# A change to a kernel

A Trainium2 kernel in raw Bass. Each change is traced through the code before it is run; then its result is given, and at the end why.

## The inputs

From the reference program:

~~~python
D_MODEL = 1024
BATCH = 1
SEQ = 1024
DEPTH = 1
N_META = 16
WINDOW = 128
BLOCK = 128
PREFIX = BLOCK
PAD_FRONT = PREFIX - N_META
ATT_HEADS = 8
ATT_KV_HEADS = 2
ATT_HEAD_DIM = 64
ATT_GROUP = ATT_HEADS // ATT_KV_HEADS
ATT_Q = ATT_HEADS * ATT_HEAD_DIM
ATT_KV = ATT_KV_HEADS * ATT_HEAD_DIM
DN_HEADS = 4
DN_HEAD_DIM = 128
DN_W = DN_HEADS * DN_HEAD_DIM
DN_CHUNK = 64
CONV_WIDTH = 4
D_FF = -(-8 * D_MODEL // (3 * 256)) * 256
RMS_EPS = 1e-6
IN_SIZES = (ATT_Q, ATT_KV, ATT_KV, DN_W, DN_W, DN_W, DN_W, DN_HEADS, DN_HEADS, D_MODEL, D_MODEL)
IN_WIDTH = ATT_Q + 2 * ATT_KV + 4 * DN_W + 2 * DN_HEADS + 2 * D_MODEL
kernel_name = "hybrid_swa_sink_gated_deltanet_parallel"
_drawn_inputs = setup_inputs
def setup_inputs(seed: int = 0) -> dict:
    key = jax.random.key(seed)
    ks = jax.random.split(key, 20)
    f32 = jnp.float32
    nrm = lambda k, shape, scale: jax.random.normal(k, shape, f32) * scale
    gain = lambda k, shape: 1.0 + 0.02 * jax.random.normal(k, shape, f32)
    dt = jnp.exp(jax.random.uniform(ks[5], (DEPTH, DN_HEADS), f32, jnp.log(1e-3), jnp.log(1e-1)))
    return {
        "x": nrm(ks[0], (BATCH, SEQ, D_MODEL), 1.0),
        "meta_tokens": nrm(ks[1], (N_META, D_MODEL), 1.0),
        "w_in": nrm(ks[2], (DEPTH, D_MODEL, IN_WIDTH), D_MODEL ** -0.5),
        "b_in": nrm(ks[3], (DEPTH, IN_WIDTH), 0.02),
        "conv_w": nrm(ks[4], (DEPTH, CONV_WIDTH, 3 * DN_W), CONV_WIDTH ** -0.5),
        "a_log": jnp.log(jax.random.uniform(ks[6], (DEPTH, DN_HEADS), f32, 1.0, 16.0)),
        "dt_bias": dt + jnp.log(-jnp.expm1(-dt)),
        "dn_norm_w": gain(ks[7], (DEPTH, DN_HEAD_DIM)),
        "att_sinks": nrm(ks[8], (DEPTH, ATT_HEADS), 1.0),
        "w_att_out": nrm(ks[9], (DEPTH, ATT_Q, D_MODEL), ATT_Q ** -0.5),
        "w_dn_out": nrm(ks[10], (DEPTH, DN_W, D_MODEL), DN_W ** -0.5),
        "w_out": nrm(ks[11], (DEPTH, D_MODEL, D_MODEL), D_MODEL ** -0.5),
        "norm_mix_pre": gain(ks[12], (DEPTH, D_MODEL)),
        "norm_mix_post": gain(ks[13], (DEPTH, D_MODEL)),
        "norm_ffn_pre": gain(ks[14], (DEPTH, D_MODEL)),
        "norm_ffn_post": gain(ks[15], (DEPTH, D_MODEL)),
        "w_ffn_in": nrm(ks[16], (DEPTH, D_MODEL, 2 * D_FF), D_MODEL ** -0.5),
        "w_ffn_out": nrm(ks[17], (DEPTH, D_FF, D_MODEL), D_FF ** -0.5),
    }
def setup_inputs(seed=0):
    import zlib
    import numpy as np
    out = dict(_drawn_inputs(seed))
    spreads = {}
    factors = {'dn_norm_w': 3.496,
     'att_sinks': 8.0,
     'norm_mix_post': 3.344,
     'norm_ffn_pre': 3.471,
     'norm_ffn_post': 4.973}
    for name, (base, spread) in spreads.items():
        noise = np.random.default_rng([zlib.crc32(name.encode()), seed]).standard_normal(out[name].shape)
        drawn = base * np.exp(spread * noise) if base else spread * noise
        out[name] = __import__('jax').numpy.asarray(drawn.astype(out[name].dtype))
    for name, factor in factors.items():
        out[name] = (out[name] * factor).astype(out[name].dtype)
    return out
~~~

## The kernel

This version passes the check below. Parts that the changes do not touch are left out, as marked.

~~~python
import concourse.bass as bass
from concourse import mybir
import numpy as np
F32 = mybir.dt.float32
F32R = mybir.dt.float32r
ACT = mybir.ActivationFunctionType
ALU = mybir.AluOpType
AX = mybir.AxisListType
P = 128
D = 1024
KT = D // P
TOK = 1024
NT = TOK // P
META = 16
LW = META + TOK
HALF = 512
# ... lines 17 to 20 left out
HD = 64
GRP = 4
Q0, K0, V0, DN0, DZ0, DAB0, G0 = 0, 512, 640, 768, 2304, 2816, 2824
N_KV, N_Q, N_DN, N_DZ, N_G, N_MERGE, N_OUT, N_FF = 0, 2, 6, 18, 22, 38, 46, 54
FF_GROUPS = [8, 8, 6]
R_BIAS, R_BG, R_PRE, R_POST, R_FPRE, R_FPOST, R_DNW, R_CONV = 0, 22, 38, 46, 54, 62, 70, 71
# ... lines 27 to 47 left out
def filled(op, c):
# ... lines 49 to 54 left out
    done = len(ops_in(0, lane)) + len(ops_in(1, lane))
# ... lines 56 to 58 left out
def build(nc, x, meta, w_in, b_in, conv_w, a_log, dt_bias, dn_norm_w, att_sinks, w_att, w_dn, w_out,
# ... lines 60 to 72 left out
    def region(start, size):
        cur = [start]
        def take(name, shape, dt=F32):
            n = 4 * int(np.prod(shape[1:]))
            t = at(name, shape, dt, cur[0])
            cur[0] += (n + 31) // 32 * 32
            assert cur[0] <= start + size, (name, cur[0] - start, size)
            return t
        return take
    raw = keep("w_raw", [P, 2, KT, P])
    whi = keep("w_hi", [P, 2, KT, P], F32R)
    wlo = keep("w_lo", [P, 2, KT, P], F32R)
    ident = keep("ident", [P, P])
    upper = keep("upper_ones", [P, P])
    ones = keep("ones", [P, P])
# ... lines 88 to 92 left out
    params = keep("params", [P, P])
# ... lines 94 to 109 left out
    R0 = top[0]
    R1 = R0 + 2 * KT * LW * 4
    R2 = R1 + 65536
# ... lines 113 to 115 left out
    take = region(R0, R1 - R0)
    h_hi = take("h_hi", [P, KT, LW], F32R)
    h_lo = take("h_lo", [P, KT, LW], F32R)
    take = region(R1, R2 - R1)
# ... lines 120 to 130 left out
    take = region(R2, R3 - R2)
# ... lines 132 to 135 left out
    take = region(R3, end - R3)
    xsq = take("x_square", [P, 2, D])
    take = region(R2 - 4 * NT * D, 4 * NT * D)
    xin = take("x_in", [P, NT, D])
    take = region(R2, R3 - R2)
# ... lines 141 to 143 left out
    take = region(R3, end - R3)
    sqc = take("qk_squares", [P, 2, LW])
    take = region(R0, R1 - R0)
# ... lines 147 to 155 left out
    take = region(R3, end - R3)
    buf.update({k: take("b_" + k, [P, DH, P]) for k in ("TT1", "attT1", "vb1", "kd1")})
    take = region(R2, R3 - R2)
    ya = take("y_att", [P, GRP, TOK])
    yd = take("y_dn", [P, DH, TOK])
    take = region(R0, R1 - R0)
    y_hi = take("y_hi", [P, KT, TOK], F32R)
    y_lo = take("y_lo", [P, KT, TOK], F32R)
    take = region(R1, R2 - R1)
    m_hi = take("m_hi", [P, KT, TOK], F32R)
    m_lo = take("m_lo", [P, KT, TOK], F32R)
    take = region(R2, R3 - R2)
    gin = take("gates_in", [P, 2, 2, TOK])
    mt = take("merge_parts", [P, 2, TOK])
# ... lines 170 to 184 stand in the diff
    facc = take("ffn_sum", [P, KT, TOK])
# ... lines 186 to 192 stand in the diff
    AS, APB = 0, 2
    def sem(name):
        return nc.alloc_semaphore(name)
    raw_in = [sem("raw_in0"), sem("raw_in1")]
    w_hi, w_lo = sem("w_hi"), sem("w_lo")
    mm_done = sem("mm_done")
    evac = [sem("evac0"), sem("evac1")]
    x_in = [sem("x_in0"), sem("x_in1")]
    x_sum, x_rs, x_nrm, x_tr, x_wt, x_hi, x_lo = (sem("x_sum"), sem("x_rs"), sem("x_nrm"), sem("x_tr"), sem("x_wt"),
                                                  sem("x_hi"), sem("x_lo"))
    par_in, par_tr, par_ok, wd_in, wd_h, wd_l = (sem("par_in"), sem("par_tr"), sem("par_ok"), sem("wd_in"),
                                                 sem("wd_h"), sem("wd_l"))
    consts, bc_in = sem("consts"), sem("bc_in")
    conv_in, conv_ok, silu_ok = sem("conv_in"), sem("conv_ok"), sem("silu_ok")
    dz_ok, gz_ok = sem("dz_ok"), sem("gz_ok")
    stored = [sem("stored0"), sem("stored1")]
    dab_mm, dab_add, dab_act, dab_g, cum_mm, cols_ok = (sem("dab_mm"), sem("dab_add"), sem("dab_act"), sem("dab_g"),
                                                        sem("cum_mm"), sem("cols_ok"))
    full = [sem("lane0_full"), sem("lane1_full"), sem("lane2_full")]
    free = [sem("lane0_read"), sem("lane1_read"), sem("lane2_read")]
    s_full, s_free, p_full, p_free = sem("score_full"), sem("score_read"), sem("probT_full"), sem("probT_read")
    qkv_in = [sem("qkv_in0"), sem("qkv_in1")]
    qk_sq, qk_sum, norm_ok, col_ok = sem("qk_sq"), sem("qk_sum"), sem("norm_ok"), sem("col_ok")
    sq_ok, rr_ok, a1_ok, a2_ok, dt_ok, dl_ok, dlb_ok, de_ok, m1_ok, w1_ok, dn_ok = (
        sem("sq_ok"), sem("rr_ok"), sem("a1_ok"), sem("a2_ok"), sem("dt_ok"), sem("dl_ok"), sem("dlb_ok"),
        sem("de_ok"), sem("m1_ok"), sem("w1_ok"), sem("dn_ok"))
    o_ok, osq_ok, ored_ok, of_ok, on_ok = sem("o_ok"), sem("osq_ok"), sem("ored_ok"), sem("of_ok"), sem("on_ok")
    win_ok, sc_ok, nm_ok, ex_ok, rec_ok, pr_ok = (sem("win_ok"), sem("sc_ok"), sem("nm_ok"), sem("ex_ok"),
                                                  sem("rec_ok"), sem("pr_ok"))
# ... lines 222 to 235 stand in the diff
        if isinstance(value, int) and value <= 0:
            return
        eng.wait_ge(s, value)
    def settle(eng):
        eng.wait_ge(consts, 1)
    def steps(eng, first, last, body, peel=0):
        for n in range(first, first + peel):
            body(n, n // 2, n % 2)
        s = first + peel
        if s == last:
            return
        assert (last - s) % 2 == 0
        if last - s == 2:
            for n in (s, s + 1):
                body(n, n // 2, n % 2)
            return
        with eng.Fori(0, (last - s) // 2) as i:
            for u in (0, 1):
                body(i * 2 + (s + u), i + (s + u) // 2, (s + u) % 2)
# ... lines 255 to 259 left out
    def delta_bank(op):
        return ps[:, 5 + lane_of(op), :].rearrange("p (h c) -> p h c", h=DH)
    def banks(b, n=2):
        return ps[:, b:b + n, :].rearrange("p a b -> p (a b)")
    def split_hi(n1, m1, u1):
        wait(nc.scalar, raw_in[u1], (m1 + 1) * 48)
        wait(nc.scalar, mm_done, n1 - 1)
        nc.scalar.activation(whi[:, u1], raw[:, u1], ACT.Copy).then_inc(w_hi, 1)
    def split_lo(n1, m1, u1):
        wait(nc.vector, w_hi, n1 + 1)
# ... lines 270 to 289 stand in the diff
    @block.sync
    def _(sp):
        sp.dma_start(xmeta[:], meta).then_inc(x_in[0], 16)
        sp.dma_start(xin[:, 0, :], x[0:P, :]).then_inc(x_in[1], 16)
        bq = b_in[Q0:Q0 + 512].rearrange("(g j c) -> g j c", g=2, c=HD)
        sp.dma_start(prow[0:GRP, 0:HD], bq[0]).then_inc(par_in, 16)
        sp.dma_start(prow[0:GRP, HD:P], bq[1]).then_inc(par_in, 16)
        for dst, cnt, src in ((GRP, 18, b_in[K0:DAB0]), (R_BG, 16, b_in[G0:G0 + 2048]), (R_PRE, 8, n_pre),
                              (R_POST, 8, n_post), (R_FPRE, 8, f_pre), (R_FPOST, 8, f_post), (R_DNW, 1, dn_norm_w),
                              (R_CONV, 48, conv_w.rearrange("k c -> (k c)"))):
            sp.dma_start(prow[dst:dst + cnt, :], src.rearrange("(t p) -> t p", p=P)).then_inc(par_in, 16)
        def load(n, m, u, pieces):
            wait(sp, w_lo, n - 1)
            for dst, src in pieces:
                sp.dma_start(dst, src).then_inc(raw_in[u], 48 // len(pieces))
# ... lines 305 to 308 left out
        def q_w2(n, m, u):
            j = n - N_Q
            wait(sp, w_lo, n - 1)
# ... lines 312 to 319 left out
        def merge_w(n, m, u):
            wait(sp, w_lo, n - 1)
            c = (n - N_MERGE) * P
            for g in range(2):
                src = w_att[g * GRP * HD:(g + 1) * GRP * HD, bass.ds(c, P)].rearrange("(j p) c -> p j c", p=HD)
                sp.dma_start(raw[g * HD:(g + 1) * HD, u, 0:4, :], src).then_inc(raw_in[u], 16)
# ... lines 326 to 329 left out
        def x_load(t, m, u):
            sp.wait_ge(x_in[u], m * 16)
            sp.dma_start(xin[:, bass.ds(t - 1, 1), :].rearrange("p a c -> p (a c)"),
                         x[bass.ds((t - 1) * P, P), :]).then_inc(x_in[u], 16)
# ... lines 334 to 336 left out
        for dst, src in ((dab_b, b_in[DAB0:DAB0 + 8]), (dtb, dt_bias), (alog, a_log), (sink, att_sinks)):
            sp.dma_start(dst[:], src.rearrange("(a c) -> a c", a=1).to_broadcast([P, src.shape[0]])).then_inc(bc_in, 16)
# ... lines 339 to 343 left out
        def store_qkv(j, parity):
            sp.wait_ge(silu_ok, j + 1)
            sp.dma_start(qkv_d[bass.ds(j, 1)].rearrange("a p c -> p (a c)"), cs[:, parity, :]).then_inc(stored[parity], 16)
# ... lines 347 to 369 left out
        sp.wait_ge(mm_done, N_MERGE)
# ... lines 371 to 373 left out
        def chunk_load(c, m, u):
            if isinstance(c, int) and c == 2:
                sp.wait_ge(full[lane_of("dS")], filled("dS", 0))
            elif not (isinstance(c, int) and c == 1):
                wait(sp, full[lane_of("P1")], filled("P1", c - 2))
# ... lines 379 to 399 left out
        sp.wait_ge(mm_done, N_OUT)
        sp.dma_start(xtok[:], x.rearrange("(t p) d -> p t d", p=P)).then_inc(xt_in, 16)
        steps(sp, N_OUT + 2, N_FF, out_w)
        def ffn_weights(n0, s0, sz):
# ... lines 404 to 406 left out
            def out_w2(n, m, u):
                load(n, m, u, [(raw[:, u, 0:sz, :],
                                w_fo[s0 * P:(s0 + sz) * P, bass.ds((n - n0 - 2 * sz) * P, P)]
                                .rearrange("(k p) c -> p k c", p=P))])
            return in_w, out_w2
        n0 = N_FF
        for gi, sz in enumerate(FF_GROUPS):
            in_w, out_w2 = ffn_weights(n0, sum(FF_GROUPS[:gi]), sz)
            if gi == 0:
                in_w(n0, n0 // 2, 0)
                in_w(n0 + 1, n0 // 2, 1)
                sp.wait_ge(x2_ok, KT)
                sp.dma_start(x2_d.rearrange("t p c -> p t c"), oT[:]).then_inc(x2_st, 16)
                steps(sp, n0 + 2, n0 + 2 * sz, in_w)
            else:
                steps(sp, n0, n0 + 2 * sz, in_w)
            steps(sp, n0 + 2 * sz, n0 + 2 * sz + KT, out_w2)
            n0 += 2 * sz + KT
# ... lines 425 to 436 stand in the diff
        g.memset(ones[:], 1.0)
        g.memset(half[:], -0.5)
        g.memset(small[:, 4:5], 1.0 / D)
        g.memset(band[:], 0.0)
        g.memset(mask_up[:], 0.0)
        g.memset(mask_low[:], 0.0)
        g.memset(ident[:], 0.0)
        g.memset(upper[:], 1.0)
        g.memset(blocks16[:], 1.0)
# ... lines 446 to 449 left out
        g.affine_select(out=ident[:], in_=ident[:], compare_op=ALU.not_equal, fill=1.0, base=0,
                        pattern=[[-1, P]], channel_multiplier=1).then_inc(consts, 1)
        g.affine_select(out=upper[:], in_=upper[:], compare_op=ALU.is_ge, fill=0.0, base=0,
# ... lines 453 to 463 left out
        g.affine_select(out=band[:, META:META + P], in_=band[:, META:META + P], compare_op=ALU.is_gt, fill=NEG,
                        base=0, pattern=[[1, P]], channel_multiplier=-1)
        g.affine_select(out=band[:, META + P:], in_=band[:, META + P:], compare_op=ALU.is_ge, fill=NEG,
                        base=0, pattern=[[-1, P]], channel_multiplier=1)
# ... lines 468 to 481 left out
        def x_low(t, u, c, w=P):
            pool.wait_ge(x_hi, t + 1)
            g.tensor_tensor(h_lo[:, :, bass.ds(c, w)], xw[:, u, 0:KT * w].rearrange("p (k c) -> p k c", k=KT),
                            h_hi[:, :, bass.ds(c, w)].bitcast(F32), ALU.subtract).then_inc(x_lo, 1)
# ... lines 486 to 499 left out
        def qk_square(j, m, u):
# ... lines 501 to 503 left out
            g.tensor_tensor(sqc[:, u, :], cs[:, u, :], cs[:, u, :], ALU.mult).then_inc(qk_sq, 1)
        steps(pool, 0, 2 * DH, qk_square, peel=2)
        pool.wait_ge(dz_ok, DH)
        g.tensor_scalar(gz[:], gz[:], params[:, R_DNW:R_DNW + 1], None, ALU.mult).then_inc(gz_ok, 1)
# ... lines 508 to 528 left out
        def lower(c, L=P):
            pool.wait_ge(dn_ok, c + 1)
            g.tensor_tensor(buf["En"][0:L, :, 0:L], buf["t1"][0:L, :, 0:L], buf["Dn"][0:L, :, 0:L],
                            ALU.subtract).then_inc(de_ok, 1)
        def plus_one(dst, src, c, signal, L=P):
            pool.wait_ge(free[lane_of(src)], filled(src, c))
            g.tensor_tensor(buf[dst][0:L, :, 0:L], buf[src][0:L, :, 0:L],
                            ident[0:L, 0:L].unsqueeze(1).to_broadcast([L, DH, L]), ALU.add).then_inc(signal, 1)
        def out_norm(c, u):
# ... lines 538 to 546 left out
            g.tensor_tensor(buf["on"][:], buf["op"][:], OF.unsqueeze(2).to_broadcast([P, DH, P]),
                            ALU.mult).then_inc(on_ok, 1)
        def windows(c, u, first=False):
# ... lines 550 to 553 left out
            g.tensor_copy(qblk[:, u], aq[:, :, bass.ds((c - 1) * P, P)]).then_inc(win_ok, 1)
        def probs(c, i):
            pool.wait_ge(rec_ok, (c - 1) * 4 + (i + 1))
            pb = prob[:, i % 2]
            g.tensor_tensor(pb, pb, small[:, 56 + 2 * (i % 2):58 + 2 * (i % 2)].unsqueeze(2)
                            .to_broadcast([P, 2, META + 2 * P]), ALU.mult).then_inc(pr_ok, 1)
# ... lines 560 to 581 left out
                plus_one("M1", "DnT", 0, m1_ok, META)
        pool.wait_ge(s_free, 1)
        pool.wait_ge(p_free, 1)
        for u in range(2):
            g.tensor_copy(kwin[:, u, 0:META], ak[:, P - META:P])
        windows(1, 1, True)
        mixer_steps(pool, mixer, last_scan)
        def merge_add(n, m, u):
            pool.wait_ge(evac[u], m + 1)
# ... lines 591 to 614 stand in the diff
            def hidden_lo(j, m, u, done=done, n0=n0):
                pool.wait_ge(u_h, j + (done + 1))
                g.tensor_tensor(u_lo[:, bass.ds(j, 1), :].rearrange("p a c -> p (a c)"), up[:],
                                u_hi[:, bass.ds(j, 1), :].rearrange("p a c -> p (a c)").bitcast(F32),
                                ALU.subtract).then_inc(u_l, 1)
# ... lines 620 to 626 stand in the diff
        a = nc.scalar
        def x_square(t, m, u):
            act.wait_ge(x_in[u], (m + 1) * 16)
            if not (isinstance(t, int) and t < 2):
                act.wait_ge(x_rs, t - 1)
            if isinstance(t, int) and t == 0:
                src, w = xmeta[:], META
            else:
                src, w = xin[:, bass.ds(t - 1, 1), :].rearrange("p a c -> p (a c)"), P
            settle(act)
            a.activation(xsq[0:w, u, :], src, ACT.Square, accum_out=small[0:w, u:u + 1]).then_inc(x_sum, 1)
        def x_high(t, u, c, w=P):
            act.wait_ge(x_wt, t + 1)
            settle(act)
            a.activation(h_hi[:, :, bass.ds(c, w)], xw[:, u, 0:KT * w].rearrange("p (k c) -> p k c", k=KT),
                         ACT.Copy).then_inc(x_hi, 1)
# ... lines 643 to 655 left out
        a.activation(wd_hi[:], wd_raw[:], ACT.Copy).then_inc(wd_h, 1)
        def bias(base, j):
            return params[:, bass.ds(j + base, 1)]
        def kv_out(n, m, u):
            split_hi(*after(n, m, u))
            act.wait_ge(mm_done, n + 1)
            dst = (ak, av)[n]
            a.activation(dst[:, P:], banks(4 * u), ACT.Identity, bias=params[:, GRP + n:GRP + n + 1])
            a.activation(dst[:, P - META:P], ps[:, 4 * u + 2, 0:META], ACT.Identity,
                         bias=params[:, GRP + n:GRP + n + 1]).then_inc(evac[u], 1)
        kv_out(0, 0, 0)
        kv_out(1, 0, 1)
        def q_out(n, m, u):
            split_hi(*after(n, m, u))
            act.wait_ge(mm_done, n + 1)
            settle(act)
            a.activation(aq[:, bass.ds(n - N_Q, 1), :].rearrange("p a c -> p (a c)"), banks(4 * u), ACT.Identity,
                         bias=bias(0, n - N_Q)).then_inc(evac[u], 1)
        steps(act, N_Q, N_DN, q_out)
        def silu_conv(j, parity):
# ... lines 676 to 682 left out
            a.activation(cs[:, parity, :], cv[:, parity, :], ACT.Silu).then_inc(silu_ok, 1)
# ... lines 684 to 686 left out
        def dn_out(n, m, u):
# ... lines 688 to 692 left out
            act.wait_ge(mm_done, n + 1)
# ... lines 694 to 696 left out
            a.activation(rawc[:, u, 3:3 + META], ps[:, 4 * u + 2, 0:META], ACT.Identity, bias=b).then_inc(evac[u], 1)
# ... lines 698 to 701 left out
        def dz_out(n, m, u):
# ... lines 703 to 706 left out
            act.wait_ge(mm_done, n + 1)
            a.activation(gz[:, n - N_DZ, :], banks(4 * u), ACT.Silu, bias=bias(R_BIAS, n - N_DZ + 18)).then_inc(dz_ok, 1)
            a.drain().then_inc(evac[u], 1)
# ... lines 710 to 737 left out
        def copy_of(op, c, L=P, dst=None):
            lane = lane_of(op)
            act.wait_ge(full[lane], filled(op, c))
            a.activation(buf[dst or op][0:L, :, 0:L], delta_bank(op)[0:L, :, 0:L], ACT.Copy).then_inc(free[lane], 1)
# ... lines 742 to 753 left out
        def probs_T(c, kv):
            act.wait_ge(p_full, (c - 1) * 2 + (kv + 2))
            a.activation(pt[0:META, 0, :], ps[0:META, APB, :], ACT.Copy)
            a.activation(pt[:, 1:3, :], ps[:, APB + 1:APB + 3, :], ACT.Copy).then_inc(p_free, 1)
        def att_out(c, kv):
            act.wait_ge(s_full, att_filled(f"O{kv}", c))
            settle(act)
            a.activation(ya[kv * HD:(kv + 1) * HD, :, bass.ds((c - 1) * P, P)],
                         ps[kv * HD:(kv + 1) * HD, AS, :].rearrange("p (j c) -> p j c", j=GRP),
                         ACT.Copy).then_inc(s_free, 1)
# ... lines 764 to 767 left out
        a.activation(buf["vn"][0:META], delta_bank("VN")[0:META], ACT.Copy).then_inc(free[lane_of("VN")], 1)
# ... lines 769 to 800 left out
        def last_scan(c, u):
            copy_of("VN", c, dst="vn")
            out_squares(c)
        mixer_steps(act, mixer, last_scan)
        act.wait_ge(full[lane_of("oT")], filled("oT", NT))
        act.wait_ge(s_free, att_filled("O1", NT))
        a.activation(y_hi[:, 0:4, :], ya[:], ACT.Copy).then_inc(y_h, 1)
        act.wait_ge(free[lane_of("oT")], filled("oT", NT))
        a.activation(y_hi[:, 4:8, :], yd[:], ACT.Copy).then_inc(y_h, 1)
        def merge_hi(n, m, u):
            split_hi(*after(n, m, u))
            act.wait_ge(mrg, n - N_MERGE + 1)
            settle(act)
# ... lines 814 to 850 stand in the diff
                    settle(act)
                    a.activation(u_hi[:, bass.ds(j, 1), :].rearrange("p a c -> p (a c)"), up[:],
                                 ACT.Copy).then_inc(u_h, 1)
            steps(act, n0, n0 + 2 * sz, gate, peel=2)
# ... lines 855 to 876 stand in the diff
        dve.wait_ge(par_tr, 1)
        v.tensor_copy(params[:, 0:NROWS], ps[:, 3, 0:NROWS]).then_inc(par_ok, 1)
        v.drain()
        def x_norm(t, u):
            dve.wait_ge(x_rs, t + 1)
            if isinstance(t, int) and t == 0:
                src, w = xmeta[:], META
            else:
                src, w = xin[:, bass.ds(t - 1, 1), :].rearrange("p a c -> p (a c)"), P
            v.tensor_scalar(xn[0:w, u, :], src, small[0:w, 6 + u:7 + u], None, ALU.mult).then_inc(x_nrm, 1)
        def x_weight(t, u, w=P):
            dve.wait_ge(x_tr, t + 1)
            if not (isinstance(t, int) and t < 2):
                dve.wait_ge(x_lo, t - 1)
            v.tensor_tensor(xw[:, u, 0:KT * w].rearrange("p (k c) -> p k c", k=KT),
                            banks(4 + 2 * u)[:, 0:KT * w].rearrange("p (k c) -> p k c", k=KT),
                            params[:, R_PRE:R_PRE + KT].unsqueeze(2).to_broadcast([P, KT, w]),
                            ALU.mult).then_inc(x_wt, 1)
# ... lines 895 to 911 left out
        v.tensor_tensor(wd_lo[:], wd_raw[:], wd_hi[:].bitcast(F32), ALU.subtract).then_inc(wd_l, 1)
# ... lines 913 to 915 left out
        def conv(n, m, u):
            split_lo(*after(n, m, u))
            j = n - N_DN
            dve.wait_ge(evac[u], m + 1)
# ... lines 920 to 928 left out
        steps(dve, N_DN, N_DZ, conv, peel=2)
# ... lines 930 to 933 left out
        v.tensor_tensor(dabx[:], ps[:, 3, 0:8 * (NT + 1)].rearrange("p (t c) -> p t c", c=8),
                        dab_b[:].unsqueeze(1).to_broadcast([P, NT + 1, 8]), ALU.add).then_inc(dab_add, 1)
        dve.wait_ge(qk_sum, 2 * DH)
        v.tensor_scalar(rr[:].rearrange("p t c -> p (t c)"), ps[:, 7, 0:8 * (NT + 1)], EPS, None,
                        ALU.add).then_inc(norm_ok, 1)
# ... lines 939 to 948 left out
        v.tensor_tensor(cols[:, :, 0:4], dabx[:, :, 0:4], tiny[:, 52:56].unsqueeze(1).to_broadcast([P, NT + 1, 4]),
                        ALU.mult).then_inc(dab_g, 1)
# ... lines 951 to 957 left out
        v.tensor_tensor(cols[:, :, 8:12], cols[:, :, 24:28], cols[:, :, 4:8], ALU.subtract).then_inc(cols_ok, 1)
# ... lines 959 to 1048 left out
            evac_of("oT", c, lambda b: v.tensor_tensor(yd[:, :, bass.ds((c - 1) * P, P)], b,
                                                       gz[:, :, bass.ds((c - 1) * P, P)], ALU.mult))
        def scores(c, i):
# ... lines 1052 to 1056 left out
            v.tensor_tensor(pb, ps[:, AS:AS + 2, 0:META + 2 * P],
                            mask[:].unsqueeze(1).to_broadcast([P, 2, META + 2 * P]), ALU.add).then_inc(s_free, 1)
# ... lines 1059 to 1066 left out
            v.tensor_tensor(tiny[:, 58 + 4 * s:60 + 4 * s], sink[:, kh:kh + 2], t0, ALU.subtract).then_inc(nm_ok, 1)
# ... lines 1068 to 1121 left out
        for i, src in enumerate((ya, yd)):
            dve.wait_ge(y_h, i + 1)
            v.tensor_tensor(y_lo[:, 4 * i:4 * i + 4, :], src[:], y_hi[:, 4 * i:4 * i + 4, :].bitcast(F32),
                            ALU.subtract).then_inc(y_l, 1)
        def merge_mul(n, m, u):
            split_lo(*after(n, m, u))
            v.drain()
            dve.wait_ge(mm_done, n + 1)
            dve.wait_ge(gate_in[u], (m - N_MERGE // 2 + 1) * 32)
            v.tensor_tensor(mt[:, 0, :], banks(4 * u), gin[:, u, 0, :], ALU.mult)
            v.tensor_tensor(mt[:, 1, :], banks(4 * u + 2), gin[:, u, 1, :], ALU.mult).then_inc(evac[u], 1)
            dve.wait_ge(m_h, n - N_MERGE + 1)
            v.tensor_tensor(m_lo[:, bass.ds(n - N_MERGE, 1), :].rearrange("p a c -> p (a c)"), mt[:, 0, :],
                            m_hi[:, bass.ds(n - N_MERGE, 1), :].rearrange("p a c -> p (a c)").bitcast(F32),
# ... lines 1136 to 1174 stand in the diff
                if split:
                    split_lo(*after(n, m, u))
                dve.wait_ge(mm_done, n + 1)
                dst = facc[:, bass.ds(n - n1, 1), :].rearrange("p a c -> p (a c)")
                if gi == 0:
                    if isinstance(n, int) and n == n1:
                        dve.wait_ge(x2_st, 16)
                    last = v.tensor_copy(dst, banks(4 * u))
                else:
                    last = v.tensor_tensor(dst, dst, banks(4 * u), ALU.add)
                last.then_inc(evac[u], 1)
                if gi == 2:
                    v.drain().then_inc(fa_ok, 1)
            if gi == 0:
                steps(dve, n1, n1 + KT, down, peel=2)
            elif gi == 1:
                v.drain()
                steps(dve, n1, n1 + KT, down)
            else:
                v.drain()
                steps(dve, n1, n1 + KT - 2, down)
                down(n1 + KT - 2, (n1 + KT - 2) // 2, 0)
# ... lines 1197 to 1209 stand in the diff
        pe.wait_ge(par_in, 160)
        TR(ps[:, 3, 0:NROWS], prow[0:NROWS, :], ident[0:NROWS, 0:NROWS]).then_inc(par_tr, 1)
        def x_tile(t, m, u, w=P):
            pe.wait_ge(x_nrm, t + 1)
            if not (isinstance(t, int) and t < 2):
                pe.wait_ge(x_wt, t - 1)
            for k in range(KT):
                last = TR(banks(4 + 2 * u)[:, k * w:(k + 1) * w], xn[0:w, u, k * P:(k + 1) * P], ident[0:w, 0:w])
            last.then_inc(x_tr, 1)
        x_tile(0, 0, 0, META)
        steps(pe, 1, NT + 1, x_tile, peel=2)
        pe.wait_ge(x_lo, NT + 1)
        for n in range(2):
            dense(n, 0, n, h_hi, h_lo, META, meta_cols=True).then_inc(mm_done, 1)
        steps(pe, N_Q, N_DN, lambda n, m, u: dense(n, m, u, h_hi, h_lo, META).then_inc(mm_done, 1))
        def conv_in_mm(n, m, u):
            dense(n, m, u, h_hi, h_lo, META, meta_cols=True).then_inc(mm_done, 1)
# ... lines 1227 to 1245 left out
        plain = lambda n, m, u: dense(n, m, u, h_hi, h_lo, META).then_inc(mm_done, 1)
# ... lines 1247 to 1253 left out
        MM(ps[:, 3, 128:128 + 4], ones[0:META, :], cols[0:META, 0, 0:4], start=True, stop=True).then_inc(cum_mm, 1)
        steps(pe, N_G + 2, N_MERGE, plain)
        for u in range(2):
            pe.wait_ge(evac[u], N_MERGE // 2)
# ... lines 1258 to 1260 left out
        TR(ps[0:META, APB, 0:P], av[:, P - META:P], ident[:]).then_inc(p_full, 1)
        def fill(op, c, L, make, *waits):
            lane = lane_of(op)
            pe.wait_ge(free[lane], filled(op, c) - 1) if not (isinstance(c, int) and filled(op, c) == 1) else None
# ... lines 1265 to 1272 left out
        def own(op, c, u, L=P, *waits):
            q = lambda t: qkv[:, u, t, 0:L]
            X = lambda k, h: buf[k][0:L, h, 0:L]
            bank = lambda h: delta_bank(op)[0:L, h, 0:L]
# ... lines 1277 to 1406 left out
        def last_scan(c, u):
            scan_of("KS", c, u, ready("TT", c))
            scan_of("P1", c, u)
            scan_of("VN", c, u, ready("KS", c))
            scan_of("dS", c, u, ready("VN", c))
            scan_of("P2", c, u)
            scan_of("oT", c, u, (on_ok, c))
        mixer_steps(pe, mixer, last_scan)
        pe.wait_ge(y_l, 2)
        def merge(n, m, u):
            wait(pe, w_lo, n + 1)
            wait(pe, evac[u], m)
# ... lines 1419 to 1468 stand in the diff
def kernel(**inputs):
    import numpy as _np
    import concourse.bacc as _bacc
    from concourse import mybir as _mybir
    from concourse.bass_utils import run_bass_kernel_spmd as _run
    nc = _bacc.Bacc("TRN2", target_bir_lowering=False, num_devices=1)
    arrays, args = {}, []
    for name in _INS:
        a = _np.ascontiguousarray(inputs[name])
# ... lines 1478 to 1481 left out
    result = nc.dram_tensor("out_0", (1, TOK, D), _mybir.dt.float32, kind="ExternalOutput").ap()
# ... lines 1483 to 1485 left out
~~~

## The check

Each version is built for the chip and then run in the instruction-level simulator with its race detector on. The run must end, and the outputs must be finite and agree with the reference within bounds. A version can fail by a data race, a semaphore race, a deadlock, NaN or inf, wrong values, a read of memory that it has not written, or a refusal by the build. The simulator fills memory that was never written with NaN and refuses most reads of bytes that still belong to an earlier tile. The race detector takes semaphore waits and drains, with what follows from them, as order. Queue order serves between TensorE's matmuls and transposes, except in the row-tile case below; on another engine it does not order a compute instruction's write after an earlier compute instruction's read, whatever the distance. It also counts as data races, when nothing orders them, two engines on one PSUM bank and 32-partition quadrant, reads included; two matmuls from different row tiles of one tiling mode into one bank and quadrant; and two Pool instructions in which different Q7 cores both read or both write the same 16 partitions, the cores being counted from each operand's start partition. A wait on an engine's compute instruction covers its earlier compute instructions. Most reads of SBUF or PSUM bytes last written under another tensor's name are refused, padding included.

## Change 1, to the kernel above

~~~diff
--- before.py
+++ after.py
@@ -170,15 +170,14 @@
     take = region(R2, R3 - R2)
     oT = take("o_T", [P, KT, TOK])
     take = region(R3, end - R3)
-    sqt = take("square", [P, TOK])
-    acc = take("square_sum", [P, TOK])
+    sqt = take("square", [P, 2, TOK])
     rb = take("rms_bc", [P, TOK])
     take = region(R0, R1 - R0)
     xtok = take("x_tokens", [P, NT, D])
-    take = region(R0, R1 - R0)
+    take = region(R1, R2 - R1)
     f_hi = take("f_hi", [P, KT, TOK], F32R)
     f_lo = take("f_lo", [P, KT, TOK], F32R)
-    take = region(R1, R2 - R1)
+    take = region(R0, R1 - R0)
     u_hi = take("u_hi", [P, KT, TOK], F32R)
     u_lo = take("u_lo", [P, KT, TOK], F32R)
     take = region(R2, R3 - R2)
@@ -186,7 +185,7 @@
     take = region(R3, end - R3)
     sg = take("silu_gate", [P, TOK])
     up = take("hidden", [P, TOK])
-    take = region(R0, R1 - R0)
+    take = region(R1, R2 - R1)
     x2b = take("x2_back", [P, KT, TOK])
     otile = take("out_tile", [P, 4, D])
     ps = nc.alloc_psum_tensor("ps", [P, 8, HALF], F32)
@@ -222,14 +221,16 @@
     pcopy = sem("pcopy")
     y_h, y_l, gate_in = sem("y_h"), sem("y_l"), [sem("gate_in0"), sem("gate_in1")]
     mrg, m_h, m_l = sem("mrg"), sem("m_h"), sem("m_l")
-    o_sq, o_acc, xt_in = sem("o_sq"), sem("o_acc"), sem("xt_in")
+    o_sq, o_sum, xt_in = sem("o_sq"), sem("o_sum"), sem("xt_in")
     n_mm, n_add, n_pow, n_dg, n_bc, n_rb = (sem("n_mm"), sem("n_add"), sem("n_pow"), sem("n_dg"), sem("n_bc"),
                                             sem("n_rb"))
     xt_ps, x2_ok, x2_st, fw, f_h, f_l = (sem("xt_ps"), sem("x2_ok"), sem("x2_st"), sem("fw"), sem("f_h"),
                                          sem("f_l"))
+    gr_ok = sem("gr_ok")
     sg_ok, up_ok, u_h, u_l = sem("sg_ok"), sem("up_ok"), sem("u_h"), sem("u_l")
-    fa_ok, x2_back, x3_ok, ot_ps, ot_ok, out_st = (sem("fa_ok"), sem("x2_back"), sem("x3_ok"), sem("ot_ps"),
-                                                   sem("ot_ok"), [sem("out_st0"), sem("out_st1")])
+    fa_ok, x2_back, x3_ok = sem("fa_ok"), sem("x2_back"), sem("x3_ok")
+    ot_ps, ot_ok = [sem("ot_ps0"), sem("ot_ps1")], [sem("ot_ok0"), sem("ot_ok1")]
+    out_st = [sem(f"out_st{i}") for i in range(4)]
     TR = nc.tensor.transpose
     MM = nc.tensor.matmul
     def wait(eng, s, value):
@@ -270,20 +271,28 @@
         nc.vector.tensor_tensor(wlo[:, u1], raw[:, u1], whi[:, u1].bitcast(F32), ALU.subtract).then_inc(w_lo, 1)
     def after(n, m, u):
         return (n + 1, m + u, 1 - u)
-    def dense(n, m, u, hi, lo, c0, nk=KT, meta_cols=False, ks=None, bank=0):
+    def dense(n, m, u, hi, lo, c0, nk=KT, meta_cols=False, ks=None, bank=0, arrive=None):
         if ks is None:
             wait(nc.tensor, w_lo, n + 1)
             wait(nc.tensor, evac[u], m)
             ks = list(range(nk))
-        last = None
         groups = [(4 * u + bank + b, c0 + b * HALF, HALF) for b in range(2)]
         if meta_cols:
             groups.append((4 * u + 2, 0, META))
-        for b, c, w in groups:
+        def chunk(k, b, c, w):
+            for i, (a, mv) in enumerate(((whi, hi), (whi, lo), (wlo, hi))):
+                last = MM(ps[:, b, 0:w], a[:, u, k, :], mv[:, k, c:c + w],
+                          start=(k == ks[0] and i == 0), stop=(k == ks[-1] and i == 2))
+            return last
+        if arrive:
             for k in ks:
-                for i, (a, mv) in enumerate(((whi, hi), (whi, lo), (wlo, hi))):
-                    last = MM(ps[:, b, 0:w], a[:, u, k, :], mv[:, k, c:c + w],
-                              start=(k == ks[0] and i == 0), stop=(k == ks[-1] and i == 2))
+                arrive(k)
+                for b, c, w in groups:
+                    last = chunk(k, b, c, w)
+        else:
+            for b, c, w in groups:
+                for k in ks:
+                    last = chunk(k, b, c, w)
         return last
     block = nc.Block()
     block.__enter__()
@@ -425,12 +434,11 @@
         sp.wait_ge(x2_st, 16)
         sp.wait_ge(mm_done, n0 - KT)
         sp.dma_start(x2b[:], x2_d.rearrange("t p c -> p t c")).then_inc(x2_back, 16)
-        def out_store(t, m, u):
-            sp.wait_ge(ot_ok, t + 1)
-            sp.dma_start(out[bass.ds(t * P, P), :], otile[:, u, :]).then_inc(out_st[u], 16)
-        steps(sp, 0, NT, out_store)
-        for u in range(2):
-            sp.wait_ge(out_st[u], 16 * (NT // 2))
+        for t in range(NT):
+            sp.wait_ge(ot_ok[t % 2], t // 2 + 1)
+            sp.dma_start(out[t * P:(t + 1) * P, :], otile[:, t % 4, :]).then_inc(out_st[t % 4], 16)
+        for u in range(4):
+            sp.wait_ge(out_st[u], 16 * (NT // 4))
     @block.gpsimd
     def _(pool):
         g = nc.gpsimd
@@ -591,24 +599,11 @@
             wait(pool, m_l, n - N_MERGE)
             g.tensor_tensor(mt[:, 0, :], mt[:, 0, :], mt[:, 1, :], ALU.add).then_inc(mrg, 1)
         steps(pool, N_MERGE, N_OUT, merge_add, peel=2)
-        def sum_squares(base, count):
-            for k in range(count):
-                pool.wait_ge(o_sq, base + k + 1)
-                if k == 0:
-                    g.tensor_copy(acc[:], sqt[:]).then_inc(o_acc, 1)
-                else:
-                    g.drain()
-                    g.tensor_tensor(acc[:], acc[:], sqt[:], ALU.add).then_inc(o_acc, 1)
         def rms_pow(r):
             pool.wait_ge(n_add, r)
             g.tensor_tensor(small[:, 0:8], small[:, 8:16], half[:].to_broadcast([P, 8]), ALU.pow).then_inc(n_pow, 1)
-        sum_squares(0, KT)
         rms_pow(1)
-        sum_squares(KT, KT)
         rms_pow(2)
-        for k in range(KT):
-            pool.wait_ge(f_h, k + 1)
-            g.tensor_tensor(f_lo[:, k, :], [sg, up][k % 2][:], f_hi[:, k, :].bitcast(F32), ALU.subtract).then_inc(f_l, 1)
         n0 = N_FF
         done = 0
         for sz in FF_GROUPS:
@@ -620,7 +615,6 @@
             steps(pool, 0, sz, hidden_lo)
             done += sz
             n0 += 2 * sz + KT
-        sum_squares(2 * KT, KT)
         rms_pow(3)
     @block.scalar
     def _(act):
@@ -814,37 +808,31 @@
             a.activation(m_hi[:, bass.ds(n - N_MERGE, 1), :].rearrange("p a c -> p (a c)"), mt[:, 0, :],
                          ACT.Copy).then_inc(m_h, 1)
         steps(act, N_MERGE, N_OUT, merge_hi, peel=0)
-        def square(src, idx):
+        def square(src, idx, u, signal=True):
             settle(act)
-            wait(act, o_acc, idx)
-            a.activation(sqt[:], src, ACT.Square).then_inc(o_sq, 1)
+            wait(act, o_sum, idx - 1)
+            a.activation(sqt[:, u, :], src, ACT.Square).then_inc(o_sq, 1)
         def out_evac(n, m, u):
             split_hi(*after(n, m, u))
             act.wait_ge(mm_done, n + 1)
             if isinstance(n, int) and n == N_OUT:
                 act.wait_ge(m_l, KT)
-            settle(act)
-            dst = oT[:, bass.ds(n - N_OUT, 1), :].rearrange("p a c -> p (a c)")
-            a.activation(dst, banks(4 * u), ACT.Copy).then_inc(evac[u], 1)
-            a.drain()
-            square(dst, n - N_OUT)
+            square(banks(4 * u), n - N_OUT, u)
+            a.activation(oT[:, bass.ds(n - N_OUT, 1), :].rearrange("p a c -> p (a c)"), banks(4 * u),
+                         ACT.Copy).then_inc(evac[u], 1)
         steps(act, N_OUT, N_FF, out_evac, peel=2)
         for k in range(KT):
             act.wait_ge(x2_ok, k + 1)
-            square(oT[:, k, :], KT + k)
-        for k in range(KT):
-            act.wait_ge(fw, k + 1)
-            a.activation(f_hi[:, k, :], [sg, up][k % 2][:], ACT.Copy).then_inc(f_h, 1)
+            a.activation(f_hi[:, k, :], oT[:, k, :], ACT.Copy, scale=params[:, R_FPRE + k:R_FPRE + k + 1]
+                         ).then_inc(f_h, 1)
+            square(oT[:, k, :], KT + k, k % 2)
         n0, done = N_FF, 0
         for gi, sz in enumerate(FF_GROUPS):
             def gate(n, m, u, n0=n0, done=done):
                 split_hi(*after(n, m, u))
                 if u == 0:
-                    act.wait_ge(mm_done, n + 1)
-                    act.wait_ge(f_l, KT)
-                    wait(act, up_ok, m - n0 // 2 + done)
-                    a.activation(sg[:], banks(0), ACT.Silu).then_inc(sg_ok, 1)
-                    a.drain().then_inc(evac[0], 1)
+                    act.wait_ge(gr_ok, m - n0 // 2 + (done + 1))
+                    a.activation(sg[:], sg[:], ACT.Silu).then_inc(sg_ok, 1)
                 else:
                     j = m - n0 // 2
                     act.wait_ge(up_ok, j + (done + 1))
@@ -855,22 +843,30 @@
             n1 = n0 + 2 * sz
             def only_split(n, m, u):
                 split_hi(*after(n, m, u))
+            def split_square(n, m, u, n1=n1):
+                if not (isinstance(n, int) and n == n1 + KT - 1):
+                    split_hi(*after(n, m, u))
+                if not (isinstance(n, int) and n == n1):
+                    k = n - n1 - 1
+                    act.wait_ge(fa_ok, k + 1)
+                    square(facc[:, bass.ds(k, 1), :].rearrange("p a c -> p (a c)"), k + 2 * KT, 1 - u)
             if gi < 2:
                 steps(act, n1, n1 + KT, only_split)
             else:
-                steps(act, n1, n1 + KT - 2, only_split)
-                only_split(n1 + KT - 2, (n1 + KT - 2) // 2, 0)
+                steps(act, n1, n1 + KT - 2, split_square, peel=2)
+                for n in (n1 + KT - 2, n1 + KT - 1):
+                    split_square(n, n // 2, n % 2)
+                act.wait_ge(fa_ok, KT)
+                square(facc[:, KT - 1, :], 3 * KT - 1, 1)
             done += sz
             n0 = n1 + KT
-        for k in range(KT):
-            act.wait_ge(fa_ok, k + 1)
-            square(facc[:, k, :], 2 * KT + k)
-        def out_copy(t, m, u):
-            act.wait_ge(ot_ps, t + 1)
-            if not (isinstance(t, int) and t < 2):
-                act.wait_ge(out_st[u], m * 16)
-            a.activation(otile[:, u, :], banks(2 * u), ACT.Copy).then_inc(ot_ok, 1)
-        steps(act, 0, NT, out_copy, peel=2)
+        for t in range(NT):
+            if t >= NT // 2 and t % 2:
+                continue
+            act.wait_ge(ot_ps[t % 2], t // 2 + 1)
+            if t >= 4:
+                act.wait_ge(out_st[t % 4], t // 4 * 16)
+            a.activation(otile[:, t % 4, :], banks(2 * (t % 4)), ACT.Copy).then_inc(ot_ok[t % 2], 1)
     @block.vector
     def _(dve):
         v = nc.vector
@@ -1136,39 +1132,50 @@
                             ALU.subtract).then_inc(m_l, 1)
         steps(dve, N_MERGE, N_OUT, merge_mul)
         steps(dve, N_OUT, N_FF, lambda n, m, u: split_lo(*after(n, m, u)))
-        def rms(r):
+        def rms(r, b0):
             dve.wait_ge(n_mm, r)
             v.tensor_scalar(small[:, 8:16], ps[:, 7, 0:8], 1.0 / D, EPS, ALU.mult, ALU.add).then_inc(n_add, 1)
             dve.wait_ge(n_pow, r)
-            v.tensor_tensor(sqt[:].rearrange("p (t c) -> p t c", c=P), ident[:].unsqueeze(1).to_broadcast([P, NT, P]),
+            v.tensor_tensor(sqt[:, 0, :].rearrange("p (t c) -> p t c", c=P),
+                            ident[:].unsqueeze(1).to_broadcast([P, NT, P]),
                             small[:, 0:8].unsqueeze(2).to_broadcast([P, NT, P]), ALU.mult).then_inc(n_dg, 1)
             dve.wait_ge(n_bc, r)
-            v.tensor_copy(rb[:], banks(5)).then_inc(n_rb, 1)
+            v.tensor_copy(rb[:], banks(b0)).then_inc(n_rb, 1)
             v.drain()
-        rms(1)
-        for k in range(KT):
+        rms(1, 4)
+        def f_low(k):
+            dve.wait_ge(f_h, k + 1)
+            v.scalar_tensor_tensor(f_lo[:, k, :], oT[:, k, :], params[:, R_FPRE + k:R_FPRE + k + 1],
+                                   f_hi[:, k, :].bitcast(F32), ALU.mult, ALU.subtract).then_inc(f_l, 1)
+        def weighted(k):
             v.scalar_tensor_tensor(oT[:, k, :], oT[:, k, :], params[:, R_POST + k:R_POST + k + 1], rb[:],
                                    ALU.mult, ALU.mult)
+        weighted(0)
+        for k in range(KT):
+            v.drain()
             dve.wait_ge(xt_ps, k + 1)
+            v.tensor_tensor(oT[:, k, :], oT[:, k, :], banks(2), ALU.add).then_inc(x2_ok, 1)
+            if k + 1 < KT:
+                weighted(k + 1)
             v.drain()
-            v.tensor_tensor(oT[:, k, :], oT[:, k, :], banks(2 * (k % 2)), ALU.add).then_inc(x2_ok, 1)
-        rms(2)
-        for k in range(KT):
-            if k >= 2:
-                dve.wait_ge(f_l, k - 1)
-            v.scalar_tensor_tensor([sg, up][k % 2][:], oT[:, k, :], params[:, R_FPRE + k:R_FPRE + k + 1], rb[:],
-                                   ALU.mult, ALU.mult).then_inc(fw, 1)
+            f_low(k)
+        rms(2, 2)
         n0, done = N_FF, 0
         for gi, sz in enumerate(FF_GROUPS):
             def prod(n, m, u, n0=n0, done=done):
                 split_lo(*after(n, m, u))
-                if u == 1:
-                    j = m - n0 // 2
-                    dve.wait_ge(mm_done, n + 1)
+                v.drain()
+                j = m - n0 // 2
+                dve.wait_ge(mm_done, n + 1)
+                if u == 0:
+                    v.tensor_tensor(sg[:], banks(0), rb[:], ALU.mult).then_inc(gr_ok, 1)
+                    v.drain().then_inc(evac[0], 1)
+                else:
+                    wait(dve, u_l, j + done)
+                    v.tensor_tensor(up[:], banks(4), rb[:], ALU.mult).then_inc(evac[1], 1)
+                    v.drain()
                     dve.wait_ge(sg_ok, j + (done + 1))
-                    wait(dve, u_l, j + done)
-                    v.tensor_tensor(up[:], banks(4), sg[:], ALU.mult).then_inc(up_ok, 1)
-                    v.drain().then_inc(evac[1], 1)
+                    v.tensor_tensor(up[:], up[:], sg[:], ALU.mult).then_inc(up_ok, 1)
             steps(dve, n0, n0 + 2 * sz, prod, peel=2)
             n1 = n0 + 2 * sz
             def down(n, m, u, n1=n1, gi=gi, split=True):
@@ -1197,13 +1204,21 @@
                 down(n1 + KT - 1, (n1 + KT - 1) // 2, 1, split=False)
             done += sz
             n0 = n1 + KT
-        rms(3)
+        rms(3, 4)
         dve.wait_ge(x2_back, 16)
-        for k in range(KT):
-            v.scalar_tensor_tensor(facc[:, k, :], facc[:, k, :], params[:, R_FPOST + k:R_FPOST + k + 1], rb[:],
-                                   ALU.mult, ALU.mult)
+        for b in range(2):
+            half_of = slice(b * HALF, (b + 1) * HALF)
+            for k in range(KT):
+                v.scalar_tensor_tensor(facc[:, k, half_of], facc[:, k, half_of],
+                                       params[:, R_FPOST + k:R_FPOST + k + 1], rb[:, half_of], ALU.mult, ALU.mult)
             v.drain()
-            v.tensor_tensor(facc[:, k, :], facc[:, k, :], x2b[:, k, :], ALU.add).then_inc(x3_ok, 1)
+            for k in range(KT):
+                last = v.tensor_tensor(facc[:, k, half_of], facc[:, k, half_of], x2b[:, k, half_of], ALU.add)
+            last.then_inc(x3_ok, 1)
+        for t in range(NT // 2 + 1, NT, 2):
+            dve.wait_ge(ot_ps[1], t // 2 + 1)
+            dve.wait_ge(out_st[t % 4], 16)
+            v.tensor_copy(otile[:, t % 4, :], banks(2 * (t % 4))).then_inc(ot_ok[1], 1)
     @block.tensor
     def _(pe):
         pe.wait_ge(consts, 1)
@@ -1419,50 +1434,84 @@
             dense(n, m, u, y_hi, y_lo, 0, ks=range(0, 4), bank=0)
             dense(n, m, u, y_hi, y_lo, 0, ks=range(4, 8), bank=2).then_inc(mm_done, 1)
         steps(pe, N_MERGE, N_OUT, merge)
-        pe.wait_ge(m_l, KT)
-        steps(pe, N_OUT, N_FF, lambda n, m, u: dense(n, m, u, m_hi, m_lo, 0).then_inc(mm_done, 1))
-        def rms(r, slot_tiles):
-            for u in range(2):
-                pe.wait_ge(evac[u], slot_tiles)
-            pe.wait_ge(o_acc, r * KT)
+        def sums(base, k, u, first=False, last=False):
+            pe.wait_ge(o_sq, k + (base + 1))
             for t in range(NT):
-                last = MM(ps[:, 7, t:t + 1], acc[:, t * P:(t + 1) * P], ones[:, 0:1], start=True, stop=True)
-            last.then_inc(n_mm, 1)
+                mm = MM(ps[:, 7, t:t + 1], sqt[:, u, t * P:(t + 1) * P], ones[:, 0:1], start=first and t == 0,
+                        stop=last and t == NT - 1)
+            mm.then_inc(o_sum, 1)
+            return mm
+        def out_tile(n, m, u):
+            first = isinstance(n, int) and n == N_OUT
+            arrive = (lambda k: pe.wait_ge(m_l, k + 1)) if first else None
+            dense(n, m, u, m_hi, m_lo, 0, arrive=arrive).then_inc(mm_done, 1)
+            if not first:
+                sums(0, n - N_OUT - 1, 1 - u, first=isinstance(n, int) and n == N_OUT + 1)
+        steps(pe, N_OUT, N_FF, out_tile, peel=2)
+        sums(0, KT - 1, 1, last=True)
+        pe.drain().then_inc(n_mm, 1)
+        def rms_rows(r, b0):
             pe.wait_ge(n_dg, r)
             for b in range(2):
-                last = MM(ps[:, 5 + b, :], ones[:], sqt[:, b * HALF:(b + 1) * HALF], start=True, stop=True)
+                last = MM(ps[:, b0 + b, :], ones[:], sqt[:, 0, b * HALF:(b + 1) * HALF], start=True, stop=True)
             last.then_inc(n_bc, 1)
-        rms(1, N_FF // 2)
+        def residual(k):
+            if k:
+                pe.wait_ge(x2_ok, k)
+            for t in range(NT):
+                last = TR(banks(2)[:, t * P:(t + 1) * P], xtok[:, t, k * P:(k + 1) * P], ident[:])
+            last.then_inc(xt_ps, 1)
         pe.wait_ge(xt_in, 16)
+        residual(0)
+        for u in range(2):
+            pe.wait_ge(evac[u], N_FF // 2)
+        rms_rows(1, 4)
+        for u in range(2):
+            pe.wait_ge(w_lo, N_FF + 1 + u)
+        pe.wait_ge(n_rb, 1)
         for k in range(KT):
-            if k >= 2:
-                pe.wait_ge(x2_ok, k - 1)
-            for t in range(NT):
-                last = TR(banks(2 * (k % 2))[:, t * P:(t + 1) * P], xtok[:, t, k * P:(k + 1) * P], ident[:])
-            last.then_inc(xt_ps, 1)
-        rms(2, N_FF // 2)
-        pe.wait_ge(f_l, KT)
+            if k + 1 < KT:
+                residual(k + 1)
+            sums(KT, k, k % 2, first=(k == 0), last=(k == KT - 1))
+            pe.wait_ge(f_l, k + 1)
+            for u in range(2):
+                for b in range(2):
+                    for i, (a, mv) in enumerate(((whi, f_hi), (whi, f_lo), (wlo, f_hi))):
+                        last = MM(ps[:, 4 * u + b, :], a[:, u, k, :], mv[:, k, b * HALF:(b + 1) * HALF],
+                                  start=(k == 0 and i == 0), stop=(k == KT - 1 and i == 2))
+                if k == KT - 1:
+                    last.then_inc(mm_done, 1)
+        pe.drain().then_inc(n_mm, 1)
         pe.wait_ge(x2_ok, KT)
-        pe.wait_ge(n_rb, 2)
+        rms_rows(2, 2)
         n0, done = N_FF, 0
         for gi, sz in enumerate(FF_GROUPS):
-            steps(pe, n0, n0 + 2 * sz, lambda n, m, u: dense(n, m, u, f_hi, f_lo, 0).then_inc(mm_done, 1))
+            steps(pe, n0 + 2 * (gi == 0), n0 + 2 * sz,
+                  lambda n, m, u: dense(n, m, u, f_hi, f_lo, 0).then_inc(mm_done, 1))
+            n1 = n0 + 2 * sz
+            def down(n, m, u, n1=n1, gi=gi, sz=sz, done=done):
+                arrive = (lambda k: pe.wait_ge(u_l, done + k + 1)) if isinstance(n, int) and n == n1 else None
+                dense(n, m, u, u_hi, u_lo, 0, nk=sz, arrive=arrive).then_inc(mm_done, 1)
+                if gi == 2 and not (isinstance(n, int) and n < n1 + 2):
+                    sums(2 * KT, n - n1 - 2, u, first=isinstance(n, int) and n == n1 + 2)
+            steps(pe, n1, n1 + KT, down, peel=4)
             done += sz
-            pe.wait_ge(u_l, done)
-            n1 = n0 + 2 * sz
-            steps(pe, n1, n1 + KT, lambda n, m, u: dense(n, m, u, u_hi, u_lo, 0, nk=sz).then_inc(mm_done, 1))
             n0 = n1 + KT
-        rms(3, n0 // 2)
+        sums(2 * KT, KT - 2, 0)
+        sums(2 * KT, KT - 1, 1, last=True)
+        pe.drain().then_inc(n_mm, 1)
+        for u in range(2):
+            pe.wait_ge(evac[u], n0 // 2)
+        rms_rows(3, 4)
         pe.wait_ge(n_rb, 3)
-        pe.wait_ge(x3_ok, KT)
-        def out_T(t, m, u):
-            if not (isinstance(t, int) and t < 2):
-                pe.wait_ge(ot_ok, t - 1)
+        for t in range(NT):
+            if t % (NT // 2) == 0:
+                pe.wait_ge(x3_ok, 1 + t // (NT // 2))
+            if t >= 4:
+                pe.wait_ge(ot_ok[t % 2], t // 2 - 1)
             for k in range(KT):
-                last = TR(banks(2 * u)[:, k * P:(k + 1) * P], facc[:, k, t * P:(t + 1) * P], ident[:])
-            last.then_inc(ot_ps, 1)
-        for t in range(NT):
-            out_T(t, t // 2, t % 2)
+                last = TR(banks(2 * (t % 4))[:, k * P:(k + 1) * P], facc[:, k, t * P:(t + 1) * P], ident[:])
+            last.then_inc(ot_ps[t % 2], 1)
     block.__exit__(None, None, None)
 _INS = ["x", "meta_tokens", "w_in", "b_in", "conv_w", "a_log", "dt_bias", "dn_norm_w", "att_sinks", "w_att_out",
         "w_dn_out", "w_out", "norm_mix_pre", "norm_mix_post", "norm_ffn_pre", "norm_ffn_post", "w_ffn_in", "w_ffn_out"]
~~~

### Trace

Step 1. Hunks in the diff's order.
- `sqt` becomes `[P, 2, TOK]` and `acc` goes. The `f_hi`/`f_lo` pair moves to R1, `u_hi`/`u_lo` to R0, `x2b`/`otile` to R1.
- Semaphores: `o_sum` replaces `o_acc`, `gr_ok` is new, and `ot_ps`, `ot_ok`, `out_st` are split; `fw` loses its users.
- `dense` gets `arrive`, a k-outer order.
- SP: the output stores use four `otile` slots.
- Pool: `sum_squares` and the `f_lo` loop go.
- ACT: `out_evac` squares from PSUM. `f_hi` comes straight from `oT` with a scale. `gate` waits on `gr_ok`, and `split_square` and the output copies are new.
- DVE: `rms(r, b0)`, `f_low`, `weighted`, a new `prod`, halved final scaling, and half of the late output copies.
- PE: `sums` into bank 7, `residual` into banks 2-3, gate/up tiles 54 and 55 computed inline, `down` with `sums`, and the output transposes.

Step 2. Space. The old `sqt` and `acc` held 4096 bytes each; the new `sqt` holds 8192. R1 is 65536 bytes: `f_hi` and `f_lo` take 32768 each, exactly full. `x2b` (32768) plus `otile` (16384) is 49152. `u_hi`/`u_lo` take 65536 in R0, which has 2*8*1040*4 = 66560. All fit.

Step 3. Does `f_hi` overwrite `m_hi` while it is read? The f_hi copy follows `x2_ok`. DVE reaches that after `n_mm` 1, which a PE drain signals after every out tile. Ordered. `xtok` in R0 waits for `mm_done >= 46`, so the merge matmuls are done with `y_hi`/`y_lo`.

Step 4. Out tiles, n = 46..53. At n=46, `arrive` waits `m_l >= k+1`. The preceding `w_lo >= 47` comes from `split_lo(46)`, which `merge_mul(45)` issues before its own `m_lo`, so there is no cycle. At n=47, m=23, `evac[1] >= 23` covers the DVE read of banks 6-7 in merge tile 45, so `sums(0, 0, 0, first=True)` may write bank 7. At n=53, ACT waits `o_sum >= 6`; sums 0..5 follow tiles 47..52. `sqt[:, 1]` was last read by sums 5, covered. Closed.

Step 5. Bank 7 accumulation. Only t=0 of k=0 has `start`. The Trainium skill's PSUM page says that such a matmul clears the bits of the whole bank on the written quadrants, and a later one without the flag overwrites where the bit is clear. Columns 1..7 therefore overwrite on k=0 and add on k=1..7. The sums come out right.

Step 6. `rms(1, 4)`. PE issues `residual(0)` (`xt_ps` 1), then waits `evac[u] >= 27`. Tiles 52 and 53 have m=26, so both arrive. `rms_rows(1, 4)` waits for `n_dg` 1. DVE gets `n_mm` 1, sends `n_add`, Pool sends `n_pow`, and DVE writes the diagonal. `n_bc` and `n_rb` follow. The last `oT` write is covered for `weighted(0)` by `evac` through `n_bc`.

Step 7. The next PE lines are
`for u in range(2): pe.wait_ge(w_lo, N_FF + 1 + u)`, which means `w_lo >= 55` and then `w_lo >= 56`. Who raises `w_lo` to 56? Each `split_lo(n1)` adds one after `wait(nc.vector, w_hi, n1 + 1)`, so the value is n1+1 once weight n1 is split. `dense` and `merge` wait `w_lo >= n+1`, in the same numbering. 56 needs weight 55.

Step 8. Splits up to this point. On DVE, `steps(dve, N_OUT, N_FF, lambda ... split_lo(*after(n, m, u)))` runs n=46..53, and `after` gives n+1, so weights 47..54: `w_lo` ends at 55. On ACT, `out_evac(53)` calls `split_hi(54)`: `w_hi` ends at 55. The u=0 wait passes; the u=1 wait needs another split.

Step 9. Is weight 55 split before PE's further progress is needed? On ACT, the next `split_hi` is in `gate(54)`, after the loop `for k in range(KT): act.wait_ge(x2_ok, k + 1)`. On DVE, the next `split_lo` is in `prod(54)`, after the KT loop and after `rms(2, 2)`. These stretches are printed in full in the diff, with no split inside.

Step 10. The loops by hand. k=0: DVE has `xt_ps` 1, adds, `x2_ok` 1, `weighted(1)`, drain. ACT sees `x2_ok` 1, writes `f_hi[:, 0]`, `f_h` 1, then squares (`o_sum >= 7` holds, `o_sum` is 8), `o_sq` 9. DVE does `f_low(0)`, `f_l` 1. k=1: DVE waits `xt_ps >= 2`. That comes only from `residual(1)`, which PE issues inside its k loop after the `w_lo >= 56` wait. ACT waits `x2_ok >= 2`, which DVE cannot give.

Step 11. The cycle: PE needs `w_lo` 56, from DVE `prod(54)` and ACT `gate(54)`; ACT needs `x2_ok` up to 8; DVE needs `xt_ps` 2; `xt_ps` 2 needs PE past the wait. Could SP or Pool break it? SP has loaded weight 55 with `in_w(n0 + 1, n0 // 2, 1)` (it needs `w_lo >= 54`) and then waits `x2_ok >= 8`. Pool waits `n_add >= 2`, after `n_mm` 2. Neither touches `w_lo` or `w_hi`. Loading the raw weight is not splitting it. The hang does not depend on timing.

Step 12. Remaining places, briefly. `sg`/`up` share bytes with `sqt`; the first `sg` write follows `n_bc` 2, and group-3 squares follow `fa_ok`, which through PE's `u_l` waits covers the reads of `up`. Parities agree: `split_square` writes half 1-u for k = n-n1-1, and `sums` reads half u for k = n-n1-2. The `x2b` load waits for all gate tiles (`mm_done >= n0 - KT`), so `f_hi`/`f_lo` are free. Final copies: tiles 5 and 7 go to DVE, the other six to ACT, and `ot_ok[1]` counts tiles 1, 3, 5, 7. No earlier fault shows.

Step 13. Weighing. Everything before the `w_lo` wait appears ordered and in range. The wait for 56 cannot be met on any schedule, since the split of weight 55 stands behind loops on ACT and DVE that need PE's next residual. The forecast is a deadlock just after the first RMS broadcast, whether found at build or in the simulator.

Verdict before the run: it deadlocks (chance of passing: 2 in 100).

### Result

The version deadlocked.

~~~text
DeadlockException: Deadlock detected!
simulate(): machine quiescent with 9 timeline(s) still parked — deadlock:
  Core 0: DVE waits for PE, PE waits for DVE.
  The program has branches, so an instruction said to be still to come may never run.
  Core 0: DVE is stuck at I-3585 (TensorTensor, kernel.py:1157): xt_ps (Sem192) is 1 and must be >= 2. PE I-7120 (Matmult, kernel.py:1462) would add 1, but comes 8 instructions after I-7112, where PE is stuck; 6 more instructions would add to it.
  Core 0: PE is stuck at I-7112 (EventSemaphore, just before kernel.py:1462): w_lo (Sem103) is 55 and must be >= 56. DVE I-3639 (TensorTensor, kernel.py:271) would add 1, but comes 37 instructions after I-3585, where DVE is stuck; 20 more instructions would add to it.
  Core 0: SP is stuck at I-529 (DMACopy, kernel.py:428): x2_ok (Sem193) is 1 and must be >= 8. DVE I-3585 (TensorTensor, kernel.py:1157) would add 1, but DVE is stuck at it; 6 more instructions would add to it.
  Core 0: PL is stuck at I-1160 (TensorTensor, kernel.py:604): n_add (Sem187) is 1 and must be >= 2. DVE I-3632 (TensorScalarPtr, kernel.py:1137) would add 1, but comes 33 instructions after I-3585, where DVE is stuck; 1 more instruction would add to it.
  Core 0: ACT is stuck at I-2223 (Activation, kernel.py:826): x2_ok (Sem193) is 1 and must be >= 2. DVE I-3585 (TensorTensor, kernel.py:1157) would add 
~~~

## Trying a fix

Steps 7 to 11 found this: PE's `w_lo` 55 against 56 and DVE's `xt_ps` 1 against 2 are the cycle. Weight 55 must be split before the residual loops, and only once. Separately, DVE's tile 5 `ot_ok[1]` increment may precede ACT's tile 3; it needs a wait.

~~~diff
--- before.py
+++ after.py
@@ -822,4 +822,5 @@
                          ACT.Copy).then_inc(evac[u], 1)
         steps(act, N_OUT, N_FF, out_evac, peel=2)
+        split_hi(N_FF + 1, N_FF // 2, 1)
         for k in range(KT):
             act.wait_ge(x2_ok, k + 1)
@@ -830,5 +831,6 @@
         for gi, sz in enumerate(FF_GROUPS):
             def gate(n, m, u, n0=n0, done=done):
-                split_hi(*after(n, m, u))
+                if not (isinstance(n, int) and n == N_FF):
+                    split_hi(*after(n, m, u))
                 if u == 0:
                     act.wait_ge(gr_ok, m - n0 // 2 + (done + 1))
@@ -1133,4 +1135,5 @@
         steps(dve, N_MERGE, N_OUT, merge_mul)
         steps(dve, N_OUT, N_FF, lambda n, m, u: split_lo(*after(n, m, u)))
+        split_lo(N_FF + 1, N_FF // 2, 1)
         def rms(r, b0):
             dve.wait_ge(n_mm, r)
@@ -1164,5 +1167,6 @@
         for gi, sz in enumerate(FF_GROUPS):
             def prod(n, m, u, n0=n0, done=done):
-                split_lo(*after(n, m, u))
+                if not (isinstance(n, int) and n == N_FF):
+                    split_lo(*after(n, m, u))
                 v.drain()
                 j = m - n0 // 2
@@ -1219,4 +1223,5 @@
             dve.wait_ge(ot_ps[1], t // 2 + 1)
             dve.wait_ge(out_st[t % 4], 16)
+            dve.wait_ge(ot_ok[1], t // 2)
             v.tensor_copy(otile[:, t % 4, :], banks(2 * (t % 4))).then_inc(ot_ok[1], 1)
     @block.tensor
~~~

Weight 55 is loaded after `w_lo` 54 and split after `mm_done` 54, when tile 53 no longer reads slot 1, so `w_lo` reaches 56 without any residual. Skipping tile 54's split keeps later counts. The new `ot_ok[1]` wait orders tile 5 after ACT's tile 3, which needs nothing from DVE's copies. No tensor grows. The main risk is another fault in the long tail that the deadlock hid. Chance of passing: 82 in 100.

The patched version passed the check.

The run confirms that the two early splits and two guards end the deadlock; the patched version was not run on a chip. The patch cures the fault and keeps the change. "must be split before the residual loops" is too narrow: before DVE's wait for `xt_ps` 2 and ACT's for `x2_ok` 2 is enough, if ACT's split, which DVE's waits for, does not itself wait for something that DVE gives only after its own. The `ot_ok[1]` wait was not tested alone, so no run shows its need, which rests on the code as set out below; it gives up an overlap of DVE's tile 5 copy with ACT's tile 3.

## Why change 1 failed

The deciding rule comes from the code: an increment must not stand behind a wait that can be met only after its consumer has gone on past its own wait for that increment. Before the change, PE sent every residual and waited for `f_l` before `dense` asked for weight 55, so `gate(54)` and `prod(54)` could still split it. The cycle depends on no timing, and the Trainium skill's page on debugging hangs lists unsatisfiable semaphore waits as a cause, so a chip would hang too (not run).

The trace in hindsight. The forecast was right, and by the true cause; steps 8 to 11 decided it.

Step 12 stops short: it counts `ot_ok[1]` over tiles 1, 3, 5 and 7 without asking what orders the two engines' increments. DVE's tile 5 waits for `ot_ps[1]` 3 and `out_st[1]` 16, neither of which needs ACT's tile 3 copy, so its increment could meet the waits of SP and PE for 2. Such an increment is ordered neither after the wait nor after the increments that the wait counted. The deadlock hid that place, and the patched version orders it; no run showed the race itself.

To carry over. When a consumer's tiles are moved into or ahead of a loop that exchanges semaphores with other engines, find where each of their operands is prepared, and check that no preparing instruction stands, in its own queue, behind a wait that can be met only after the consumer has gone on.
